# A change to a kernel

A Trainium2 kernel in Tile. Each change is traced through the code before it is run; then its result is given, and at the end why.

## The inputs

From the reference program:

~~~python
D_MODEL = 1024
BATCH = 1
SEQ = 1024
DEPTH = 1
HEAD_DIM = 64
NSA_HEADS = 8
NSA_KV = 2
NSA_REP = NSA_HEADS // NSA_KV
RWKV_HEADS = 8
NSA_WIDTH = NSA_HEADS * HEAD_DIM
RWKV_WIDTH = RWKV_HEADS * HEAD_DIM
MIX_WIDTH = NSA_WIDTH + RWKV_WIDTH
KV_WIDTH = NSA_KV * HEAD_DIM
ROPE_DIM = HEAD_DIM // 4
ROPE_THETA = 500000.0
CMP_BLOCK = 32
CMP_STRIDE = 16
CMP_HIDDEN = 256
SEL_BLOCK = 64
SEL_TOPK = 8
WINDOW = 512
Q_BLOCK = 128
DECAY_RANK = 64
ICLR_RANK = 64
RWKV_SHIFT_WIDTH = 3 * RWKV_WIDTH + DECAY_RANK + ICLR_RANK
IN_SIZES = (NSA_WIDTH, KV_WIDTH, KV_WIDTH, KV_WIDTH, KV_WIDTH, KV_WIDTH, KV_WIDTH,
            3 * NSA_HEADS, NSA_WIDTH, RWKV_SHIFT_WIDTH, RWKV_WIDTH)
IN_WIDTH = sum(IN_SIZES)
SCALE = HEAD_DIM ** -0.5
RMS_EPS = 1e-6
GN_EPS = 64e-5
NEG_INF = -1e30
FORCE_BONUS = 1e3
kernel_name = "hymba_nsa_rwkv7_hybrid"
_drawn_inputs = setup_inputs
def setup_inputs(seed: int = 0) -> dict:
    key = jax.random.key(seed)
    ks = jax.random.split(key, 24)
    f32 = jnp.float32
    def nrm(k, shape, scale):
        return jax.random.normal(k, shape, f32) * scale
    L = DEPTH
    return {
        "x": nrm(ks[0], (BATCH, SEQ, D_MODEL), 1.0),
        "norm_g": 1.0 + nrm(ks[1], (L, D_MODEL), 0.05),
        "w_in": nrm(ks[2], (L, D_MODEL, IN_WIDTH), D_MODEL ** -0.5),
        "cmp_pos_k": nrm(ks[3], (L, CMP_BLOCK, HEAD_DIM), 0.1),
        "cmp_w1_k": nrm(ks[4], (L, CMP_BLOCK * HEAD_DIM, CMP_HIDDEN), (CMP_BLOCK * HEAD_DIM) ** -0.5),
        "cmp_w2_k": nrm(ks[5], (L, CMP_HIDDEN, HEAD_DIM), CMP_HIDDEN ** -0.5),
        "cmp_pos_v": nrm(ks[6], (L, CMP_BLOCK, HEAD_DIM), 0.1),
        "cmp_w1_v": nrm(ks[7], (L, CMP_BLOCK * HEAD_DIM, CMP_HIDDEN), (CMP_BLOCK * HEAD_DIM) ** -0.5),
        "cmp_w2_v": nrm(ks[8], (L, CMP_HIDDEN, HEAD_DIM), CMP_HIDDEN ** -0.5),
        "shift_mu": jax.random.uniform(ks[9], (L, RWKV_SHIFT_WIDTH), f32),
        "decay_w0": jax.random.uniform(ks[10], (L, RWKV_WIDTH), f32, -4.0, 1.0),
        "decay_up": nrm(ks[11], (L, DECAY_RANK, RWKV_WIDTH), 0.1 * DECAY_RANK ** -0.5),
        "iclr_a0": nrm(ks[12], (L, RWKV_WIDTH), 0.5),
        "iclr_up": nrm(ks[13], (L, ICLR_RANK, RWKV_WIDTH), 0.5 * ICLR_RANK ** -0.5),
        "k_k": 0.85 + nrm(ks[14], (L, RWKV_WIDTH), 0.05),
        "k_a": 1.0 + nrm(ks[15], (L, RWKV_WIDTH), 0.05),
        "r_k": nrm(ks[16], (L, RWKV_WIDTH), 0.1),
        "gn_w": 1.0 + nrm(ks[17], (L, RWKV_WIDTH), 0.05),
        "gn_b": nrm(ks[18], (L, RWKV_WIDTH), 0.02),
        "w_out": nrm(ks[19], (L, MIX_WIDTH, D_MODEL), MIX_WIDTH ** -0.5),
        "final_g": 1.0 + nrm(ks[20], (D_MODEL,), 0.05),
    }
def setup_inputs(seed=0):
    import zlib
    import numpy as np
    out = dict(_drawn_inputs(seed))
    spreads = {}
    factors = {'cmp_pos_k': 8.0,
     'cmp_w1_k': 3.713,
     'cmp_w2_k': 3.753,
     'cmp_pos_v': 6.011,
     'decay_up': 8.0,
     'k_k': 6.378,
     'k_a': 2.952,
     'gn_w': 3.099,
     'gn_b': 7.681}
    for name, (base, spread) in spreads.items():
        noise = np.random.default_rng([zlib.crc32(name.encode()), seed]).standard_normal(out[name].shape)
        drawn = base * np.exp(spread * noise) if base else spread * noise
        out[name] = __import__('jax').numpy.asarray(drawn.astype(out[name].dtype))
    for name, factor in factors.items():
        out[name] = (out[name] * factor).astype(out[name].dtype)
    return out
~~~

## The kernel

This version passes the check below. Parts that the changes do not touch are left out, as marked.

~~~python
import math
from contextlib import ExitStack
import numpy as np
import concourse.bass as bass
import concourse.tile as tile
from concourse import mybir
from concourse.masks import make_identity
FT = mybir.dt.float32
FR = mybir.dt.float32r
BF = mybir.dt.bfloat16
I32 = mybir.dt.int32
AF = mybir.ActivationFunctionType
OP = mybir.AluOpType
# ... lines 14 to 16 left out
S = 1024
D = 1024
# ... lines 19 to 23 left out
def shape_constants():
# ... lines 25 to 28 left out
    inv = f32(500000.0) ** (-np.arange(half, dtype=f32) / f32(half))
# ... lines 30 to 63 left out
def trunk_kernel(ctx, tc, x, norm_g, w_in, cmp_pos_k, cmp_w1_k, cmp_w2_k, cmp_pos_v, cmp_w1_v,
# ... lines 65 to 67 left out
    V, A, G, T = nc.vector, nc.scalar, nc.gpsimd, nc.tensor
    def plain(a):
        return a.bitcast(FT) if a.dtype == FR else a
    def dma(o, i):
        return nc.sync.dma_start(plain(o), plain(i))
# ... lines 73 to 75 left out
    def pool(stack, name, side=None, space=None, bufs=1):
        kw = dict(name=name, bufs=bufs, reuse_waits="tile")
# ... lines 78 to 81 left out
        return stack.enter_context(tc.tile_pool(**kw))
    const = ctx.enter_context(tc.tile_pool(name="const", bufs=1, side="left"))
    small = ctx.enter_context(tc.tile_pool(name="small", bufs=2, side="left"))
    dram = ctx.enter_context(tc.tile_pool(name="dram", bufs=1, space=DRAM))
    proj_stack, start_stack, rwkv_stack, elem_stack = (ExitStack() for _ in range(4))
    pj = pool(proj_stack, "pj", "left")
# ... lines 88 to 90 left out
    def st(dt=FT, name="st"):
        return pj.tile([128, 512], dt, tag="st", name=name, bufs=3)
    def mm(o, l, r, start=True, stop=True):
        return T.matmul(o, l, r, start=start, stop=stop)
# ... lines 95 to 155 left out
        V.tensor_scalar(ii, v.bitcast(I32), 1, None, op0=OP.arith_shift_right)
# ... lines 157 to 173 left out
    dQ = dram.tile([512, S], FT, name="dQ")
    dU = dram.tile([128, 3, 512], FR, name="dU")
    dG = dram.tile([2, 40, S], FR, name="dG")
    dQH = dram.tile([512, S], FR, name="dQH")
    dQL = dram.tile([512, S], FR, name="dQL")
    dKH = [dram.tile([128, S], FR, name=f"dKH{b}") for b in range(2)]
    dKL = [dram.tile([128, S], FR, name=f"dKL{b}") for b in range(2)]
    dKC = [dram.tile([128, S], FT, name=f"dKC{b}") for b in range(2)]
    dKF = [dram.tile([128, S], FT, name=f"dKF{b}") for b in range(2)]
# ... lines 183 to 190 left out
    wv = w_in.rearrange("l (k p) c -> p (l k) c", p=128)
    gt = const.tile([128, 8, 24], FT, name="gt")
    def start_stage():
        sp = pool(start_stack, "start", "right")
# ... lines 195 to 201 left out
        wh, wl = [], []
        raws = []
        for q in range(4):
            dma(xts[q + 1], xr[q + 1])
            raw = sp.tile([128, 2, 280], FT, name=f"vr{q}")
# ... lines 207 to 215 left out
        for raw in raws:
# ... lines 217 to 223 left out
        for t in range(8):
            xt = xts[t]
# ... lines 226 to 241 left out
            pv = p.rearrange("p (k t) -> p k t", t=128)
            A.activation(hh[half][:, :, o], pv, AF.Copy)
            V.tensor_tensor(hl[half][:, :, o], pv, hh[half][:, :, o].bitcast(FT), op=OP.subtract)
        for t in range(8):
            half, o = t // 4, slice((t % 4) * 128, (t % 4) * 128 + 128)
            if t == 5:
                prepare_constants(prow)
                G.tensor_copy(pair01, pair)
            p = psJ("pv")
            for k in range(8):
                a, b = hh[half][:, k, o], hl[half][:, k, o]
                mm(p[:, :280], a, wh[k], start=(k == 0), stop=False)
                mm(p[:, :280], b, wh[k], start=False, stop=False)
                mm(p[:, :280], a, wl[k], start=False, stop=(k == 7))
            vs_ = st()
            A.activation(vs_[:, 0:256], p[:, 0:256], AF.Copy)
# ... lines 258 to 260 left out
        V.tensor_scalar(gt, gt, 0.5, 0.5, op0=OP.mult, op1=OP.add)
        up = sp.tile([128, 3, 512], FR, name="up")
        for i in range(2):
            A.activation(up[:, i, :], ups[i], AF.Copy)
            r = slice(i * 64, i * 64 + 64)
            G.tensor_tensor(up[r, 2, :], ups[i][r], up[r, i, :].bitcast(FT), op=OP.subtract)
        dma(dU, up)
        ar_ = sp.tile([40, 2, S], FT, name="augr")
        dma(ar_, aug.rearrange("b p t -> p b t"))
# ... lines 270 to 320 stand in the diff
        def through(self, name):
            last = [g.name for g in self.groups].index(name)
            while self.at < last or (self.at == last and self.gen is not None):
                self.step(1)
    def shifted(i, outs):
        last = []
        def use(p, half):
            mt = pj.tile([128, 513], FT, tag="mt", name="mt", bufs=1)
            if half == 0:
                G.memset(mt[:, 0:1], 0.0)
            else:
                G.tensor_copy(mt[:, 0:1], last[0])
            A.activation(mt[:, 1:513], p, AF.Copy, scale=mu(i))
            if half == 0:
                last.append(small.tile([128, 1], FT, tag="last", name="last"))
                G.tensor_copy(last[0], mt[:, 512:513])
            V.scalar_tensor_tensor(outs[half], p, omm(i), mt[:, 0:512], op0=OP.mult, op1=OP.add)
        return use
    wS = pj.tile([128, S], FR, name="wS")
    aS = pj.tile([128, S], FR, name="aS")
    up_f = {}
    state = [None]
    HP = [slice(0, 64), slice(64, 128)]
    OP_ = [slice(64, 128), slice(0, 64)]
    def r2(name, bufs, shape=(128, 512), dt=FT):
        return rw.tile(list(shape), dt, tag=name, name=name, bufs=bufs)
    def e2(name, bufs, shape=(128, 512)):
        return re.tile(list(shape), FT, tag=name, name=name, bufs=bufs)
    def s2t():
        return e2("s2", 5)
    def psb1(tag, bufs=1):
        return lambda name: rps.tile([128, 512], FT, tag=tag, name=name, bufs=bufs)
    psE, psB, psN, psC, psY = psb1("E"), psb1("B", 2), psb1("N"), psb1("C"), psb1("Y")
    def v3(t, n=64):
        return t.rearrange("p (c t) -> p c t", t=n)
    FI = (slice(0, 256), slice(256, 512))
    def wkv_load(n):
        fp, qd = n // 4, n % 4
        ts_ = slice(qd * 256, qd * 256 + 256)
        rkv = [e2("mix" + "rkv"[i], 2) for i in range(3)]
        for i in range(3):
            dma(rkv[i].rearrange("p (f t) -> p f t", f=2),
                dM[i].rearrange("f p t -> p f t")[:, 2 * fp:2 * fp + 2, ts_])
        if qd == 0:
            up_f[fp] = rw.tile([128, 3, 256], FR, tag="up", name="up", bufs=1)
            dma(up_f[fp], dU[:, :, fp * 256:fp * 256 + 256])
        U[n] = dict(rkv=rkv)
    def wkv_elementwise(n):
        fp, qd = n // 4, n % 4
        r, k, v = U[n]["rkv"]
        hs = slice(qd * 256, qd * 256 + 256)
        up = up_f[fp]
        sq = s2t()
        for fi in range(2):
            A.activation(sq[:, FI[fi]], k[:, FI[fi]], AF.Square, scale=kkc(2 * fp + fi))
        p = psE("pss")
        for c in range(4):
# ... lines 378 to 383 stand in the diff
        p = psE("pw")
        for fi in range(2):
            fs = slice(fi * 128, fi * 128 + 128)
            mm(p[:, FI[fi]], up[:, 0, fs], wS[:, hs], stop=False)
            mm(p[:, FI[fi]], up[0:64, 2, fs], wS[0:64, hs], start=False)
        cum = s2t()
        for fi in range(2):
# ... lines 391 to 401 stand in the diff
            mm(p[:, FI[fi]], up[:, 1, fs], aS[:, hs], stop=False)
            mm(p[:, FI[fi]], up[64:128, 2, fs], aS[64:128, hs], start=False)
        th = s2t()
        for fi in range(2):
            A.activation(th[:, FI[fi]], p[:, FI[fi]], AF.Tanh, bias=ha0(2 * fp + fi), scale=0.5)
        yield
        pn = psE("pn")
        for c in range(4):
            T.transpose(pn[:, c * 128:(c + 1) * 128], rn[:, c * 128:(c + 1) * 128], ident)
        kkn = s2t()
        for fi in range(2):
            V.scalar_tensor_tensor(kkn[:, FI[fi]], k[:, FI[fi]], kkc(2 * fp + fi), pn[:, FI[fi]],
# ... lines 414 to 438 stand in the diff
        U[n].update(ar=ar, bk=bk, PC=PC, v=v, dg=dg)
        yield
        p = psE("pbon")
        mm(p, ones2, rk)
        sv = s2t()
        V.tensor_tensor(sv, p, v, op=OP.mult)
        dma(dS[n], sv)
        yield
    def wkv_products(n):
        u = U[n]
        ar, bk, v = u["ar"], u["bk"], u["v"]
        g = [r2(f"g{e}", 3, (128, 8, 2, 64)) for e in range(2)]
        cr = r2("cr", 1, (128, 8, 32))
        dA = dram.tile([2, 2, 8, 32, 32], FT, tag="dA", name="dA", bufs=2)
        dT = dram.tile([2, 2, 8, 32, 32], FT, tag="dT", name="dT", bufs=2)
        for q in range(2):
            p = [psB("pp"), psB("pp")]
            for c in range(4):
                for e in range(2):
                    l = bk[HP[e], q * 4 + c, e:e + 2, :].rearrange("p a t -> p (a t)")
                    mm(p[e][:, c * 128:(c + 1) * 128], l, ar[HP[e], q * 4 + c, :, :])
            for e in range(2):
                V.tensor_tensor(g[e][:, q * 4:q * 4 + 4].rearrange("p c a t -> p c (a t)"),
                                p[e].rearrange("p (c t) -> p c t", t=128),
                                pair01.unsqueeze(1).to_broadcast([128, 4, 128]), op=OP.mult)
            yield
        b2 = bk[:, :, 0:2, :].rearrange("p c a t -> p c (a t)")
        V.tensor_tensor(b2, b2, u["PC"].unsqueeze(2).to_broadcast([128, 8, 128]), op=OP.mult)
        b3 = bk[64:128, :, 2, :]
        G.tensor_tensor(b3, b3, u["PC"][64:128].unsqueeze(2).to_broadcast([64, 8, 64]), op=OP.mult)
        for e in range(2):
# ... lines 470 to 473 left out
            dma(g[e][HP[e], :, 0, :], ar[HP[e], :, 0, :])
        la = r2("la", 1, (128, 32, 32))
        for q in range(4):
            dma(la[q * 32:(q + 1) * 32], dA.rearrange("e b c s t -> (e b c) s t"))
        lt = r2("lt", 1, (128, 8, 32))
        dma(lt.rearrange("p a b -> p (a b)"), misc[:, M_LANE:M_END])
        tmp = r2("ltmp", 1, (128, 80))
        tt = r2("tt", 2, (128, 8, 64))
        yield
        for e in range(2):
            G.memset(tt[e * 64 + 32:e * 64 + 64, :, 0:32], 0.0)
        for j in range(31):
            m, n = j // 4 + 1, 31 - j
            tv = tmp[:, :m * n].rearrange("p (m n) -> p m n", n=n)
            G.tensor_tensor(tv, la[:, j:j + 1, j + 1:].to_broadcast([128, m, n]),
                            lt[:, :m, j:j + 1].to_broadcast([128, m, n]), op=OP.mult)
            G.tensor_tensor(lt[:, :m, j + 1:], lt[:, :m, j + 1:], tv, op=OP.add)
# ... lines 491 to 497 left out
                    dT[e, b].rearrange("c s t -> s c t"))
        u.update(g=g, tt=tt, cr=cr)
        yield
    def wkv_values(n):
        u = U[n]
# ... lines 503 to 508 stand in the diff
                T.transpose(p[e][:, c * 64:(c + 1) * 64],
                            bk[HP[e], c, e:e + 2, :].rearrange("p a t -> p (a t)"), ident[HP[e], HP[e]])
        for e in range(2):
            A.activation(bt[e].rearrange("p a b -> p (a b)"), p[e], AF.Copy)
        yield
        p = psB("pvt")
        for c in range(8):
            for e in range(2):
                mm(p[OP_[e], c * 64:(c + 1) * 64], v[HP[e], c * 64:(c + 1) * 64], center[HP[e], HP[e]])
        for e in range(2):
            A.activation(x1[e][OP_[e]].rearrange("p a b -> p (a b)"), p[OP_[e]], AF.Copy)
        u.update(x1=x1, bt=bt)
        yield
    def wkv_inverse(n):
        u = U[n]
        tt, cr = u["tt"], u["cr"]
        t11 = r2("t11", 1, (128, 8, 32))
        for e in range(2):
            rows = slice(e * 64, e * 64 + 32)
            V.transpose(t11[rows], tt[rows, :, 0:32])
        yield
        p = psN("px")
        for c in range(8):
            for e in range(2):
                rows, orow = slice(e * 64, e * 64 + 32), slice(e * 64 + 32, e * 64 + 64)
                mm(p[orow, c * 32:(c + 1) * 32], cr[rows, c, :], t11[rows, c, :])
        xs = t11
        for e in range(2):
            orow = slice(e * 64 + 32, e * 64 + 64)
            A.activation(xs[orow].rearrange("p a b -> p (a b)"), p[orow, :256], AF.Copy)
        yield
        p = psN("pt12")
        for c in range(8):
            for e in range(2):
                rows, orow = slice(e * 64, e * 64 + 32), slice(e * 64 + 32, e * 64 + 64)
                mm(p[rows, c * 32:(c + 1) * 32], xs[orow, c, :], tt[orow, c, 32:64])
        for e in range(2):
            rows = slice(e * 64, e * 64 + 32)
            V.tensor_copy(tt[rows, :, 32:64], p[rows, :256].rearrange("p (c t) -> p c t", t=32))
        yield
    def wkv_chain(n):
# ... lines 550 to 558 stand in the diff
            pc = psC("pc")
            pv = pc[:, 0:384].rearrange("p (f w) -> p f w", w=192)
            z = small.tile([128, 2, 64], FT, tag="z", name="z", bufs=1)
# ... lines 562 to 568 stand in the diff
                   stop=False)
            yield
            for fi, e in pairs:
                mm(pv[HP[e], fi, 64:128], tt[HP[e], sl[fi], :], z[HP[e], fi, :])
            to, at_ = (x1, c + 1) if c < 3 else (U[n + 1]["x1"], 0) if qd < 3 else (None, 0)
            if to:
# ... lines 575 to 589 stand in the diff
                   stop=(fi == 1))
            if c == 3:
                sq, y = r2("nq", 1), r2("ny", 1)
                A.activation(sq, py, AF.Square)
                for fi in range(2):
                    A.activation(y[:, FI[fi]], py[:, FI[fi]], AF.Copy, scale=gnw(2 * fp + fi))
                u.update(sq=sq, y=y)
            yield
    def wkv_norm(n):
        u = U[n]
        fp, qd, sq, y = n // 4, n % 4, u["sq"], u["y"]
        p = psN("pvar")
        for c in range(4):
# ... lines 603 to 608 stand in the diff
        pn = psN("pyn")
        for c in range(4):
            T.transpose(pn[:, c * 128:(c + 1) * 128], rs[:, c * 128:(c + 1) * 128], ident)
        sv = r2("nq", 1)
        dma(sv, dS[n])
        V.tensor_tensor(y, y, pn, op=OP.mult)
        for fi in range(2):
            V.scalar_tensor_tensor(y[:, FI[fi]], y[:, FI[fi]], gnb(2 * fp + fi), sv[:, FI[fi]],
                                   op0=OP.add, op1=OP.add)
        dma(dY.rearrange("f p t -> p f t")[:, 2 * fp:2 * fp + 2, qd * 256:qd * 256 + 256],
            y.rearrange("p (f t) -> p f t", f=2))
        yield
    def silu2(dst):
        def use(p, half):
            o = st(name="silu")
            A.activation(o, p, AF.Tanh, scale=0.5)
            V.scalar_tensor_tensor(o, o, 1.0, p, op0=OP.add, op1=OP.mult)
            dma(dst[:, half * 512:half * 512 + 512], o)
        return use
    def split_out(scale, dfull, dh, dl, rows0):
        def use(p, half):
            hs = slice(half * 512, half * 512 + 512)
            a, ah, al = st(FT, "spa"), st(FR, "sph"), st(FR, "spl")
            A.activation(a, p, AF.Copy, scale=scale)
            A.activation(ah, a, AF.Copy)
            V.tensor_tensor(al, a, ah.bitcast(FT), op=OP.subtract)
            dma(dfull[rows0:rows0 + 128, hs], a)
            for e in range(2):
                r = slice(e * 64 + 16, e * 64 + 64)
# ... lines 638 to 641 left out
    def rotate(n, srcs, dhs, dls):
        rows = 16 * n
        ct, sn = c4([128, S], FT, "ropc"), c4([128, S], FT, "rops")
        for i, tb in enumerate((ct, sn)):
            dma(tb[:rows], rope[i:i + 1].to_broadcast([n, 16, S]))
        a, w = c4([128, S], FT, "ropa"), c4([128, S], FT, "ropw")
        per = n // len(srcs)
        for i, sr in enumerate(srcs):
            v = sr.rearrange("(h d) t -> h d t", d=64)
            dma(a[i * per * 16:(i + 1) * per * 16], v[:, 0:16, :])
            for h in range(per):
                o = (i * per + h) * 16
                dma(w[o:o + 8], v[h, 8:16, :])
                dma(w[o + 8:o + 16], v[h, 0:8, :])
        yield
        G.tensor_tensor(a[:rows], a[:rows], ct[:rows], op=OP.mult)
        G.tensor_tensor(w[:rows], w[:rows], sn[:rows], op=OP.mult)
        yield
        G.tensor_tensor(a[:rows], a[:rows], w[:rows], op=OP.add)
        h_, l_ = c4([128, S], FR, "roph"), c4([128, S], FR, "ropl")
        G.tensor_copy(h_[:rows], a[:rows])
        yield
        G.tensor_tensor(l_[:rows], a[:rows], h_[:rows].bitcast(FT), op=OP.subtract)
        for i in range(len(srcs)):
            for d, t in ((dhs[i], h_), (dls[i], l_)):
                dma(d.rearrange("(h d) t -> h d t", d=64)[:, 0:16, :],
                    t[i * per * 16:(i + 1) * per * 16])
        yield
    def compress(b, w1, w2):
        kc = []
        for g in range(2):
            k2 = c4([128, S], FT, "kc2")
            dma(k2[0:64, :], dKC[b][g * 64:g * 64 + 64, :])
            dma(k2[64:128, 0:1023], dKC[b][g * 64:g * 64 + 64, 1:1024])
            kc.append(k2.rearrange("p (b s) -> p s b", s=16))
        w1v = w1.rearrange("l (u p) c -> p (l u) c", p=128)
        w2t = cp.tile([128, 2, 64], FT, tag="w2", name="w2", bufs=1)
        dma(w2t, w2.rearrange("l (n p) d -> p (l n) d", p=128))
        s2 = cp.tile([128, 2, 126], FT, tag="cs2", name="cs2", bufs=1)
        def load(q):
            wt = c4([128, 4, 256], FT, "w1")
            dma(wt, w1v[:, q * 4:q * 4 + 4, :])
            return wt
        def pick(q):
# ... lines 686 to 702 stand in the diff
            wt = ready.pop(0)
            for u in range(4):
                for n in range(2):
                    mm(p[:, n * 126:n * 126 + 126], wt[:, u, n * 128:(n + 1) * 128],
                       xt[:, u].rearrange("p g b -> p (g b)"), start=(q == 0 and u == 0 and n == 0),
# ... lines 708 to 715 stand in the diff
        V.scalar_tensor_tensor(s2, s2, 1.0, p2, op0=OP.add, op1=OP.mult)
        yield
        p = psE("pcm2")
        if b == 0:
            G.memset(kcD, 0.0)
            for n in range(2):
                for e in range(2):
                    mm(p[e * 64:e * 64 + 64, :126], w2t[:, n, :], s2[:, n, :], start=(n == 0),
                       stop=(n == 1))
            for e in range(2):
                es = slice(e * 64, e * 64 + 64)
                A.activation(kcD[es, :, e, 0:63], p[es, :126].rearrange("p (g b) -> p g b", g=2),
                             AF.Copy, scale=0.5)
        else:
            V.memset(vc, 0.0)
            for n in range(2):
                for g in range(2):
                    mm(p[g * 64:g * 64 + 63, :64], s2[:, n, g * 63:g * 63 + 63], w2t[:, n, :],
                       start=(n == 0), stop=(n == 1))
            for g in range(2):
                A.activation(vc[g * 64:g * 64 + 63, :], p[g * 64:g * 64 + 63, :64], AF.Copy, scale=0.5)
        yield
    K1, K2, vt = {}, {}, []
    def load_keys(b):
        for g in range(2):
            gs = slice(g * 64, g * 64 + 64)
            k1 = ka.tile([128, S], FR, name=f"k1{b}{g}")
            dma(k1[0:64, :], dKH[b][gs, :])
            G.tensor_copy(k1[64:128, :], k1[0:64, :].bitcast(FT))
            K1[b, g] = k1
        for g in range(2):
            gs = slice(g * 64, g * 64 + 64)
            k2 = ka.tile([104, S], FR, name=f"k2{b}{g}")
# ... lines 749 to 755 left out
    def load_queries(i, n):
        L = {"n": n}
# ... lines 758 to 762 left out
        L["q1"] = aq.tile([128, 8, 128], FR, tag="q1", name="q1", bufs=2)
        dma(L["q1"][0:64], hv)
        dma(L["q1"][64:128], lv)
        for b in range(2):
            L["q2", b] = aq.tile([104, 8, 128], FR, tag="q2", name="q2", bufs=3)
            if n == 0:
                G.tensor_copy(L["q2", b][0:64], L["q1"][0:64].bitcast(FT))
            else:
                dma(L["q2", b][0:64], hv)
        return L
    def compressed(i, L):
        p = psM("pcs")
        mm(p, identb, cmb[:, i:i + 1, :].to_broadcast([128, 8, 64]), stop=False)
        for j in range(4):
            mm(p[:, j * 128:(j + 1) * 128], L["qt"][:, j, :],
# ... lines 778 to 781 left out
        V.tensor_reduce(m8, s8, axis=AX.X, op=OP.max)
        pe = h2("pc", 2, (128, 8, 64))
        V.tensor_tensor(pe, s8, m8.unsqueeze(2).to_broadcast([128, 8, 64]), op=OP.subtract)
        A.activation(pe, pe, AF.Exp)
        z8 = sm.tile([128, 8], FT, tag="z8", name="z8")
        V.tensor_reduce(z8, pe, axis=AX.X, op=OP.add)
        V.reciprocal(z8, z8)
        if i == 0:
            V.tensor_scalar(z8, z8, row31, None, op0=OP.mult)
        gv = gt[:, i, :].rearrange("p (h b) -> p h b", b=3)[:, :, 0]
        pw = h2("pc", 2, (128, 4, 2, 64))
# ... lines 793 to 799 stand in the diff
            b4 = sp[:, :, 0:64].rearrange("p g (j k) -> p g j k", k=4)
            im = sm.tile([128, 2, 16], FT, tag="im", name="im")
            hf_ = sm.tile([128, 2, 16], FT, tag="imh", name="imh")
            V.tensor_reduce(im, a4[:, :, :, 0:3], axis=AX.X, op=OP.add)
            V.tensor_tensor(hf_, a4[:, :, :, 3], b4[:, :, :, 3], op=OP.add)
            V.scalar_tensor_tensor(im, hf_, 0.5, im, op0=OP.mult, op1=OP.add)
            V.tensor_tensor(im, im, impb[:, (i - 4) * 16:(i - 3) * 16].unsqueeze(1)
                            .to_broadcast([128, 2, 16]), op=OP.add)
# ... lines 808 to 819 left out
        V.tensor_tensor(pw.rearrange("p r g c -> p g r c"), pe.rearrange("p (g r) c -> p g r c", g=2),
                        pg.rearrange("p (g r) -> p g r", g=2).unsqueeze(3)
                        .to_broadcast([128, 2, 4, 64]), op=OP.mult)
# ... lines 823 to 838 left out
    def row_max(i, b, L):
        k0 = span(i, b)
# ... lines 841 to 843 left out
        q1 = L["q1"]
# ... lines 845 to 880 left out
        V.tensor_tensor(L["q2", b][64:104], p[64:104, None, :128].to_broadcast([40, 8, 128]),
                        rowsel[64:104, :].unsqueeze(2).to_broadcast([40, 8, 128]), op=OP.mult)
        yield
    def row_max_pieces(i, b):
        k0 = span(i, b)
# ... lines 886 to 890 left out
    class Branch:
# ... lines 892 to 909 left out
        def values(self, kt):
            if kt == 0:
                self.po = psO("po")
            pr = self.pr.pop(kt)
            for g in range(2):
                mm(self.po[g * 64:g * 64 + 64, :], vt[self.b][:, self.k0 + kt, g * 64:g * 64 + 64],
                   pr[:, g * 512:(g + 1) * 512], start=(kt == 0), stop=(kt == self.nk - 1))
            if kt == 0:
                self.acc = pr
            else:
                s = a2("acc", 2, (128, 1024)) if kt == 1 else self.acc
                G.tensor_tensor(s, self.acc, pr, op=OP.add)
                self.acc = s
            if kt == self.nk - 1:
                self.ps = a2("pos", 1)
                A.activation(self.ps, self.po, AF.Copy)
# ... lines 926 to 963 left out
    def load_w_out():
        wn = w_out.rearrange("l (n x) c -> (l n) x c", x=512)
        for k in (4, 5, 6, 7, 0, 1, 2, 3):
            raw = f4([128, D], FT, "wor")
            if k < 4:
                for g in range(2):
                    r0 = g * 256 + k * 64
# ... lines 971 to 991 left out
        G.tensor_tensor(yr, yr, sr, op=OP.mult)
        A.activation(yr, yr, AF.Copy, scale=0.5)
        split_mix(i, 4, yr)
    def output(i, tags=(0, 0)):
        mh, ml = mix[i]
        xt = f4([128, D], FT, "xt")
# ... lines 998 to 1037 left out
    def g_wda():
        ts = [None, None]
        sh = shifted(12, ts)
        def use(p, half):
            t = ts[half] = st()
            sh(p, half)
            hs = slice(half * 512, half * 512 + 512)
            lo = st(FR)
            A.activation(t[0:64], t[0:64], AF.Tanh)
            for r, o, d in ((HP[0], HP[1], wS), (HP[1], HP[0], aS)):
                A.activation(d[r, hs], t[r], AF.Copy)
                V.tensor_tensor(lo[r], t[r], d[r, hs].bitcast(FT), op=OP.subtract)
                dma(d[o, hs], lo[r])
        return Group("wda", [(C_WD, 128, 0)], use)
    def g_gr(f):
        return Group(f"gr{f}", [(C_GR + f * 128, 128, 0)], silu2(dSR[f]))
    def g_kc(b):
        def use(p, half):
            a = st(name="kca")
            A.activation(a, p, AF.Copy)
            dma(dKC[b][:, half * 512:half * 512 + 512], a)
        return Group(f"kc{b}", [((C_KC, C_VC)[b], 128, 0)], use)
    def g_k(b):
        return Group(("ks", "kw")[b], [((C_KS, C_KW)[b], 128, 0)], split_out(1.0, dKF[b], dKH[b], dKL[b], 0))
    def g_q(r):
        return Group(f"q{r}", [(C_Q + r * 128, 128, 0)], split_out(0.125, dQ, dQH, dQL, r * 128))
    def g_gn(r):
        return Group(f"gn{r}", [(C_GN + r * 64, 64, 0), (C_GN + 256 + r * 64, 64, 64)], silu2(dSG[r]))
    groups = ([g_wda()] + [g_rkv(f, i) for f in range(4) for i in range(3)] + [g_kc(0), g_kc(1)]
              + [g_k(0), g_k(1)] + [g_q(r) for r in range(4)] + [g_gn(r) for r in range(4)]
# ... lines 1068 to 1078 stand in the diff
            for _ in gen:
                pass
    def weave(n, sides, quota):
        chain = wkv_chain(n)
        for j in range(12):
            with tc.high_priority(offset=200000):
                next(chain)
            filler.step(quota // 2)
            for gen in sides.get(j, ()):
                piece(gen)
            filler.step(quota - quota // 2)
        whole(chain)
# ... lines 1091 to 1095 left out
    cmp_stack = ExitStack()
    def c4(shape, dt, name):
        return cp.tile(shape, dt, tag="c4", name=name, bufs=6)
    def load_masks():
        for h, (m, src) in enumerate(((maskb.rearrange("p a b -> p (a b)"), 0),
                                      (cmb.rearrange("p a b -> p (a b)"), L_CM))):
            lc = st(name="lc")
            dma(lc, late[:, src:src + 512])
            G.tensor_copy(m, lc)
    def open_keys():
        nonlocal cp
        elem_stack.close()
        cp = pool(cmp_stack, "cp", "right")
    cp = None
    filler.through("v1")
    wkv_load(0)
    wkv_load(1)
# ... lines 1113 to 1184 stand in the diff
    sm = pool(ctx, "sm", "right", bufs=2)
    ps = pool(ctx, "ps2", "right", PSUM)
    def psb(tag, bufs):
        return lambda name: ps.tile([128, 512], FT, tag=tag, name=name, bufs=bufs)
    psT, psS, psM = psb("T", 2), psb("S", 2), psb("M", 2)
    PEQ = {mybir.EngineType.PE}
    nmt = [[ka.tile([128, 104], FT, name=f"nm{b}{j}") for j in range(2)] for b in range(2)]
    for b in range(2):
        for j in range(2):
            G.memset(nmt[b][j][:, 0:96], 0.0)
# ... lines 1195 to 1197 left out
    G.memset(ones64, 1.0)
    keep = ka.tile([128, L_END - L_IMP], FT, name="keep")
    impb, row31, rowsel = keep[:, 0:64], keep[:, 64:65], keep[:, 65:73]
    aq_stack = ExitStack()
    aq = pool(aq_stack, "aq", "right")
    def h2(name, bufs, shape=(128, 512)):
        return aq.tile(list(shape), FT, tag=name, name=name, bufs=bufs)
    TILES = (1, 5, 4, 3, 6, 2, 7, 0)
    with tc.manual_schedule(engines=PEQ):
        L = load_queries(TILES[0], 0)
# ... lines 1208 to 1212 left out
        comp, rm0, rm1 = compressed(TILES[0], L), row_max(TILES[0], 0, L), row_max(TILES[0], 1, L)
        filler.step(36)
        for gen, n in ((comp, 10), (rm0, 5), (rm0, 5), (comp, 5), (rm0, 5), (rm0, 5), (comp, 5),
                       (rm1, 5), (rm1, 5), (rm1, 5), (rm1, 5), (rm0, 8), (rm1, 0)):
            next(gen)
            filler.step(n)
        for gen in (comp, rm0, rm1):
# ... lines 1220 to 1222 left out
    at = pool(ctx, "at", "left")
# ... lines 1224 to 1227 left out
        return pso.tile([128, 512], FT, tag="P", name=name, bufs=1)
    def a2(name, bufs, shape=(128, 512)):
        return at.tile(list(shape), FT, tag=name, name=name, bufs=bufs)
    def f4(shape, dt, name):
        return at.tile(shape, dt, tag="f4", name=name, bufs=2)
    def w4(shape, dt, name):
        return at.tile(shape, dt, tag="w4", name=name, bufs=16)
# ... lines 1235 to 1237 left out
    class Side:
        def __init__(self):
            self.pieces = []
        def add(self, gen, n, start=0.0, stop=1.0):
            for k in range(n):
                self.pieces.append((start + (stop - start) * (k + 0.5) / n, len(self.pieces), gen))
        def at(self, gen, steps, nk):
# ... lines 1245 to 1251 left out
    def run(br, side):
        for kt in range(br.nk):
            br.scores(kt)
            late_values.append((br, kt))
            side.emit((kt + 0.6) / br.nk)
            if len(late_values) > 1:
                u, k = late_values.pop(0)
                u.values(k)
            side.emit((kt + 1) / br.nk)
    before = None
    wout = load_w_out()
    with tc.manual_schedule(engines=PEQ):
        for n, i in enumerate(TILES):
# ... lines 1265 to 1268 left out
            for b in range(2):
                side = Side()
# ... lines 1271 to 1288 left out
            L = L1
# ... lines 1290 to 1302 left out
def kernel(**inputs):
# ... lines 1304 to 1308 left out
    for name in _INS + _CONST:
        a = np.ascontiguousarray(given[name])
        arrays[f"in_{name}_dram"] = a
        args.append(nc.dram_tensor(f"in_{name}_dram", a.shape, mybir.dt.from_np(a.dtype),
                                   kind="ExternalInput").ap())
    for i, (shape, dtype) in enumerate(_OUTS):
        dt = mybir.dt.from_np(np.dtype(dtype))
        args.append(nc.dram_tensor(f"out_{i}_dram", shape, dt, kind="ExternalOutput").ap())
# ... lines 1317 to 1321 left out
~~~

## The check

Each version is built for the chip and then run in the instruction-level simulator with its race detector on. The run must end, and the outputs must be finite and agree with the reference within bounds. A version can fail by a data race, a semaphore race, a deadlock, NaN or inf, wrong values, a read of memory that it has not written, or a refusal by the build. The simulator fills memory that was never written with NaN and refuses most reads of bytes that still belong to an earlier tile. Tile gives a tile its slot at its first write; tiles of one tag take their slots in the order in which the code first writes them, while other ready work may be reordered; a deadlock over slots is found when the kernel is built.

## Change 1, to the kernel above

~~~diff
--- before.py
+++ after.py
@@ -270,51 +270,65 @@
         ag = sp.tile([40, 2, S], FR, name="aug")
         A.activation(ag, ar_, AF.Copy)
         dma(dG.rearrange("b p t -> p b t"), ag)
-    def load_w(pieces, name, q):
-        ks = slice(4 * q, 4 * q + 4)
-        raw = pj.tile([128, 4, 128], FT, tag="wr", name=name + "r", bufs=1)
-        for src, n, dst in pieces:
-            dma(raw[:, :, dst:dst + n], wv[:, ks, src:src + n])
-        wh = pj.tile([128, 4, 128], FR, tag="wh", name=name + "h", bufs=3)
-        wl = pj.tile([128, 4, 128], FR, tag="wl", name=name + "l", bufs=3)
-        A.activation(wh, raw, AF.Copy)
-        V.tensor_tensor(wl, raw, wh.bitcast(FT), op=OP.subtract)
-        return wh, wl
+    def behind(later, earlier):
+        if earlier is not None:
+            tc.add_manual_dep(later.ins, earlier.ins.name,
+                              mybir.DependencyInfo(mybir.DependencyClass.Sync,
+                                                   mybir.DependencyReason.DATA), reason="buffer")
+        return later
     class Group:
         def __init__(self, name, pieces, use):
             self.name, self.pieces, self.use, self.w = name, pieces, use, []
-        def load(self, n):
-            while len(self.w) < n:
-                self.w.append(load_w(self.pieces, self.name, len(self.w)))
+        def fetch(self, q, after=None):
+            ks = slice(4 * q, 4 * q + 4)
+            self.raw = pj.tile([128, 4, 128], FT, tag="wr", name=self.name + "r", bufs=1)
+            for src, n, dst in self.pieces:
+                behind(dma(self.raw[:, :, dst:dst + n], wv[:, ks, src:src + n]), after)
+        def split(self, after=None):
+            wh = pj.tile([128, 4, 128], FR, tag="wh", name=self.name + "h", bufs=3)
+            wl = pj.tile([128, 4, 128], FR, tag="wl", name=self.name + "l", bufs=3)
+            behind(A.activation(wh, self.raw, AF.Copy), after)
+            self.w.append((wh, wl))
+            return behind(V.tensor_tensor(wl, self.raw, wh.bitcast(FT), op=OP.subtract), after)
         def run(self):
             for half in range(2):
                 p = psJ("p_" + self.name)
                 for k in range(8):
                     wh, wl = (t[:, k % 4, :] for t in self.w[k // 4])
                     a, b = hh[half][:, k, :], hl[half][:, k, :]
-                    mm(p, wh, a, start=(k == 0), stop=False)
-                    yield
-                    mm(p, wl, a, start=False, stop=False)
-                    yield
-                    mm(p, wh, b, start=False, stop=(k == 7))
+                    yield mm(p, wh, a, start=(k == 0), stop=False)
+                    yield mm(p, wl, a, start=False, stop=False)
+                    ins = mm(p, wh, b, start=False, stop=(k == 7))
                     if k == 7:
                         self.use(p, half)
-                    yield
+                    yield ins
     class Filler:
         def __init__(self, groups):
-            self.groups, self.at, self.gen = groups, -1, None
+            self.groups, self.at, self.gen, self.i, self.cut = groups, -1, None, 0, None
+        def weights(self, ins):
+            if self.at + 1 == len(self.groups):
+                return
+            g = self.groups[self.at + 1]
+            if self.i == 2:
+                g.fetch(0, self.cut)
+            elif self.i == 22:
+                g.fetch(1, g.split(ins))
+            elif self.i == 40:
+                self.cut = g.split(ins)
         def step(self, n):
             while n and self.at < len(self.groups):
                 if self.gen is None:
                     self.at += 1
                     if self.at == len(self.groups):
                         return
-                    self.groups[self.at].load(2)
-                    for g in self.groups[self.at + 1:self.at + 2]:
-                        g.load(1)
-                    self.gen = self.groups[self.at].run()
+                    if self.at == 0:
+                        for q in range(2):
+                            self.groups[0].fetch(q)
+                            self.cut = self.groups[0].split()
+                    self.gen, self.i = self.groups[self.at].run(), 0
                 try:
-                    next(self.gen)
+                    self.weights(next(self.gen))
+                    self.i += 1
                     n -= 1
                 except StopIteration:
                     self.gen = None
@@ -378,6 +392,7 @@
             mm(p[:, 2 * c:2 * c + 2], sq[:, c * 128:(c + 1) * 128], mi[:, 0:128:64])
         ss = small.tile([128, 8], FT, tag="kss", name="kss")
         V.tensor_scalar(ss, p[:, :8], 1e-24, None, op0=OP.max)
+        yield
         rn = s2t()
         rsqrt(small, ss, 8, "krs", v3(rn))
         yield
@@ -391,11 +406,11 @@
             A.activation(cum[:, FI[fi]], p[:, FI[fi]], AF.Tanh, bias=hw0(2 * fp + fi), scale=0.5)
         V.tensor_scalar(cum, cum, -0.5 * DECAY, -0.5 * DECAY, op0=OP.mult, op1=OP.add)
         V.tensor_tensor_scan(cum, rst, cum, 0.0, op0=OP.mult, op1=OP.add)
+        yield
         P = s2t()
         A.activation(P, cum, AF.Exp)
         iP = s2t()
         A.activation(iP, cum, AF.Exp, scale=-1.0)
-        yield
         p = psE("pa_")
         for fi in range(2):
             fs = slice(fi * 128, fi * 128 + 128)
@@ -414,25 +429,28 @@
                                    op0=OP.mult, op1=OP.mult)
         ar = r2("ar", 3, (128, 8, 2, 64))
         bk = e2("bk", 1, (128, 8, 3, 64))
-        kk3, P3, iP3, th3 = v3(kkn), v3(P), v3(iP), v3(th)
+        kk3, P3, iP3 = v3(kkn), v3(P), v3(iP)
         V.scalar_tensor_tensor(ar[:, :, 0, 1:], kk3[:, :, 1:], -1.0, P3[:, :, :63],
                                op0=OP.mult, op1=OP.mult)
         A.activation(ar[:, :, 0, 0:1], kk3[:, :, 0:1], AF.Copy, scale=-1.0)
+        G.tensor_tensor(ar[:, :, 1, :], v3(r), P3, op=OP.mult)
+        yield
+        th3 = v3(th)
         V.scalar_tensor_tensor(kkn, th, 1.0, kkn, op0=OP.add, op1=OP.mult)
         V.scalar_tensor_tensor(bk[:, :, 0, :], kk3, 0.5, iP3, op0=OP.mult, op1=OP.mult)
         for fi in range(2):
             V.tensor_scalar(th[:, FI[fi]], th[:, FI[fi]], ka2(2 * fp + fi), ka1(2 * fp + fi),
                             op0=OP.mult, op1=OP.add)
         G.tensor_tensor(th, th, k, op=OP.mult)
+        A.activation(bk[64:128, :, 2, :], bk[64:128, :, 0, :], AF.Copy)
+        yield
         V.tensor_tensor(bk[:, :, 1, :], th3, iP3, op=OP.mult)
-        A.activation(bk[64:128, :, 2, :], bk[64:128, :, 0, :], AF.Copy)
-        G.tensor_tensor(ar[:, :, 1, :], v3(r), P3, op=OP.mult)
+        PC = small.tile([128, 8], FT, tag="PC", name="PC", bufs=4)
+        V.tensor_copy(PC, P3[:, :, 63])
         rk = s2t()
         for fi in range(2):
             V.scalar_tensor_tensor(rk[:, FI[fi]], r[:, FI[fi]], rkc(2 * fp + fi), th[:, FI[fi]],
                                    op0=OP.mult, op1=OP.mult)
-        PC = small.tile([128, 8], FT, tag="PC", name="PC", bufs=4)
-        V.tensor_copy(PC, P3[:, :, 63])
         dg = r2("dg", 3, (128, 8, 64))
         G.tensor_tensor(dg, id2.unsqueeze(1).to_broadcast([128, 8, 64]),
                         PC.unsqueeze(2).to_broadcast([128, 8, 64]), op=OP.mult)
@@ -503,6 +521,9 @@
         bk, v = u["bk"], u["v"]
         x1 = [r2(f"x1{e}", 2, (128, 8, 64)) for e in range(2)]
         bt = [r2(f"bt{e}", 2, (128, 8, 64)) for e in range(2)]
+        if n % 4 == 0:
+            for e in range(2):
+                G.memset(x1[e][HP[e], 0:8:4, :], 0.0)
         p = [psB("pbt"), psB("pbt")]
         for c in range(8):
             for e in range(2):
@@ -550,9 +571,6 @@
         u = U[n]
         fp, qd = n // 4, n % 4
         g, x1, bt, tt, ar, dg = (u[k] for k in ("g", "x1", "bt", "tt", "ar", "dg"))
-        if qd == 0:
-            for e in range(2):
-                G.memset(x1[e][HP[e], 0:8:4, :], 0.0)
         py = psY("py")
         pairs = [(fi, e) for fi in range(2) for e in range(2)]
         for c in range(4):
@@ -562,7 +580,7 @@
             sl = (c, 4 + c)
             for fi, e in pairs:
                 mm(pv[HP[e], fi, 0:64], g[e][:, sl[fi], 0, :], x1[e][:, sl[fi], :])
-            V.tensor_copy(z, pv[:, :, 0:64])
+            gate["V"] = V.tensor_copy(z, pv[:, :, 0:64])
             for fi, e in pairs:
                 o = slice(sl[fi] * 64, sl[fi] * 64 + 64)
                 mm(py[HP[e], o], x1[e][HP[e], sl[fi], :], ar[HP[e], sl[fi], 1, :], start=(fi == 0),
@@ -575,15 +593,15 @@
                 for fi, e in pairs:
                     mm(pv[HP[e], fi, 128:192], dg[HP[e], sl[fi], :], x1[e][HP[e], sl[fi], :],
                        start=(fi == 0), stop=False)
-            V.tensor_copy(x1[0][HP[0], c:8:4, :], pv[HP[0], :, 64:128])
-            A.activation(x1[1][HP[1], c:8:4, :], pv[HP[1], :, 64:128], AF.Copy)
+            gate["V"] = V.tensor_copy(x1[0][HP[0], c:8:4, :], pv[HP[0], :, 64:128])
+            gate["A"] = A.activation(x1[1][HP[1], c:8:4, :], pv[HP[1], :, 64:128], AF.Copy)
             yield
             if to:
                 for fi, e in pairs:
                     mm(pv[HP[e], fi, 128:192], bt[e][:, sl[fi], :], x1[e][:, sl[fi], :],
                        start=False, stop=(fi == 1))
-                V.tensor_copy(to[0][HP[0], at_:8:4, :], pv[HP[0], :, 128:192])
-                A.activation(to[1][HP[1], at_:8:4, :], pv[HP[1], :, 128:192], AF.Copy)
+                gate["V"] = V.tensor_copy(to[0][HP[0], at_:8:4, :], pv[HP[0], :, 128:192])
+                gate["A"] = A.activation(to[1][HP[1], at_:8:4, :], pv[HP[1], :, 128:192], AF.Copy)
             for fi, e in pairs:
                 o = slice(sl[fi] * 64, sl[fi] * 64 + 64)
                 mm(py[HP[e], o], x1[e][:, sl[fi], :], g[e][:, sl[fi], 1, :], start=False,
@@ -603,6 +621,7 @@
             mm(p[:, 2 * c:2 * c + 2], sq[:, c * 128:(c + 1) * 128], mi[:, 0:128:64])
         vv = small.tile([128, 8], FT, tag="yss", name="yss")
         V.tensor_scalar(vv, p[:, :8], 1.0 / 64, 64e-5, op0=OP.mult, op1=OP.add)
+        yield
         rs = r2("nq", 1)
         rsqrt(small, vv, 8, "yrs", v3(rs))
         yield
@@ -686,17 +705,13 @@
             xt = cp.tile([128, 4, 2, 63], FT, tag="xc", name="xc", bufs=1)
             uh, o = q // 2, (q % 2) * 8
             pos = cols[:, 41 + 16 * b + 4 * q:45 + 16 * b + 4 * q]
-            for g in range(2):
-                V.tensor_tensor(xt[:, :, g, :], kc[g][:, o:o + 8:2, uh:uh + 63],
-                                pos.unsqueeze(2).to_broadcast([128, 4, 63]), op=OP.add)
+            for g, en in enumerate((V, G)):
+                en.tensor_tensor(xt[:, :, g, :], kc[g][:, o:o + 8:2, uh:uh + 63],
+                                 pos.unsqueeze(2).to_broadcast([128, 4, 63]), op=OP.add)
             return xt
-        yield
-        ready = [load(0)]
-        yield
-        ready.append(load(1))
+        ready = [load(q) for q in range(4)]
         yield
         xt = pick(0)
-        ready.append(load(2))
         yield
         p = psE("pcm")
         for q in range(4):
@@ -708,8 +723,6 @@
                        stop=(q == 3 and u == 3 and n == 1))
             if q < 3:
                 xt = pick(q + 1)
-                if q == 0:
-                    ready.append(load(3))
                 yield
         p2 = p[:, 0:252].rearrange("p (n c) -> p n c", n=2)
         A.activation(s2, p2, AF.Tanh, scale=0.5)
@@ -793,7 +806,7 @@
         if i >= 4:
             V.tensor_tensor(pe, pe, z8.unsqueeze(2).to_broadcast([128, 8, 64]), op=OP.mult)
             sp = sm.tile([128, 2, 68], FT, tag="sp", name="sp")
-            V.memset(sp[:, :, 0:4], 0.0)
+            tc.keep_in_program_order(V.memset(sp[:, :, 0:4], 0.0))
             V.tensor_reduce(sp[:, :, 4:68], pe.rearrange("p (g r) c -> p g c r", g=2),
                             axis=AX.X, op=OP.add)
             a4 = sp[:, :, 4:68].rearrange("p g (j k) -> p g j k", k=4)
@@ -1068,11 +1081,15 @@
               + [g_gr(r) for r in range(4)])
     groups = {g.name: g for g in groups}
     filler = Filler([groups[n] for n in
-                     ("wda r0 r1 k0 k1 v0 v1 kc0 kc1 r2 k2 r3 k3 v2 v3 ks kw q0 q1 q2 q3 "
+                     ("wda r0 r1 k0 k1 v0 v1 r2 k2 r3 k3 v2 v3 kc0 kc1 ks kw q0 q1 q2 q3 "
                       "gn1 gn0 gn2 gn3 gr0 gr1 gr2 gr3").split()])
     U = {}
+    gate = {}
     def piece(gen):
-        with tc.high_priority(offset=100000):
+        with ExitStack() as s_:
+            s_.enter_context(tc.high_priority(offset=100000))
+            for ins in gate.values():
+                s_.enter_context(tc.issue_after(ins.ins))
             return next(gen, None)
     def whole(gen):
         with tc.high_priority(offset=100000):
@@ -1113,72 +1130,83 @@
     whole(wkv_elementwise(0))
     whole(wkv_products(0))
     whole(wkv_values(0))
-    filler.through("kc0")
+    filler.through("r2")
     whole(wkv_elementwise(1))
-    filler.through("kc1")
+    filler.through("k2")
     prod = wkv_products(1)
     whole(prod)
-    filler.through("r2")
+    filler.through("r3")
     whole(wkv_inverse(0))
-    filler.through("k2")
+    filler.through("k3")
     load_masks()
-    with tc.manual_schedule(engines={mybir.EngineType.PE, mybir.EngineType.Pool}):
+    E = mybir.EngineType
+    with tc.manual_schedule(engines={E.PE, E.Pool}):
         keys = []
+        nxt_elem = wkv_load(2) or wkv_elementwise(2)
+        def call(f):
+            f()
+            yield
         for n in range(8):
             sides = {}
             def side(gen, *steps):
                 for j in steps:
                     sides.setdefault(j, []).append(gen)
+            elem = nxt_elem
+            if n < 7:
+                side(wkv_values(n + 1), 0, 1)
+                inv = wkv_inverse(n + 1)
+            if n < 6:
+                side(elem, *((0, 1, 2, 3, 3, 4, 5, 8) if n == 0 else (0, 1, 2, 3, 4, 5, 8)))
+            if 0 < n < 7:
+                side(prod, 0, 1, 2, 3, 4, 5)
             if n > 0:
-                side(wkv_norm(n - 1), 0, 3)
-            if 0 < n < 7:
-                side(prod, 0, 1, 2, 3, 4, 5, 6)
+                side(wkv_norm(n - 1), 0, 2, 4)
+            if n < 6:
+                prod = wkv_products(n + 2)
+                side(prod, 6, 7, 7, 10, 11)
+            if n < 5:
+                def ahead(n=n):
+                    if n == 1:
+                        filler.through("v3")
+                    wkv_load(n + 3)
+                nxt_elem = wkv_elementwise(n + 3)
+                side(call(ahead), 6)
+                side(nxt_elem, 11)
             if n < 7:
-                side(wkv_values(n + 1), 0, 1, 1)
-                side(wkv_inverse(n + 1), 9, 10, 11)
-            if n < 6:
-                if n == 2:
-                    filler.through("v3")
-                wkv_load(n + 2)
-                elem = wkv_elementwise(n + 2)
-                prod = wkv_products(n + 2)
-                side(elem, 0, 1, 2, 3, 8)
-                side(prod, 6, 7, 7, 11)
+                side(inv, 9, 10, 11)
             if n == 6:
-                filler.through("q3")
-                def first():
-                    open_keys()
-                    keys.append(rotate(4, dKF, dKH, dKL))
-                    next(keys[0])
-                    keys.append(compress(0, cmp_w1_k, cmp_w2_k))
-                    next(keys[1])
-                    yield
+                side(call(open_keys), 1)
+                def comp(b, w1, w2):
+                    keys.append(compress(b, w1, w2))
+                    next(keys[-1])
+                def rot(*a):
+                    keys.append(rotate(*a))
+                    next(keys[-1])
                 def nxt(k):
-                    next(keys[k])
-                    yield
-                def new(g):
-                    keys.append(g)
-                    next(g)
-                    yield
-                side(first(), 1)
-                for k, j in ((0, 4), (0, 5), (1, 5), (0, 6), (1, 6), (1, 7), (1, 8), (1, 9), (1, 10),
-                             (1, 11)):
-                    side(nxt(k), j)
+                    side(call(lambda: next(keys[k])), j)
+                side(call(lambda: comp(0, cmp_w1_k, cmp_w2_k)), 1)
+                for j in (4, 6, 7, 8, 9, 10):
+                    nxt(0)
+                side(call(lambda: comp(1, cmp_w1_v, cmp_w2_v)), 9)
+                j = 11
+                nxt(1)
             if n == 7:
-                side(nxt(1), 0)
-                side(new(rotate(8, [dQ], [dQH], [dQL])), 0)
-                side(new(compress(1, cmp_w1_v, cmp_w2_v)), 1)
-                for k, j in ((3, 2), (2, 3), (3, 3), (2, 4), (3, 4), (2, 5), (3, 5), (3, 6), (3, 7),
-                             (3, 8), (3, 9)):
-                    side(nxt(k), j)
+                for j in (0, 1, 2, 3, 4):
+                    nxt(1)
+                side(call(lambda: rot(4, dKF, dKH, dKL)), 1)
+                for j in (5, 6, 7):
+                    nxt(2)
+                side(call(lambda: (filler.through("q3"), rot(8, [dQ], [dQH], [dQL]))), 4)
+                for j in (8, 9, 10):
+                    nxt(3)
             weave(n, sides, (7, 7, 7, 8, 8, 8, 7, 7)[n])
         for g in keys:
             assert next(g, None) is None
         norm = wkv_norm(7)
         next(norm)
-        filler.step(6)
         next(norm)
-        whole(norm)
+        filler.step(12)
+        next(norm)
     cmp_stack.close()
     rwkv_stack.close()
     ka = pool(ctx, "ka", "right")
~~~

### Trace

1. Hunks in order.
 - `load_w` becomes `Group.fetch`/`split` with `behind` edges. Tags `wr` (bufs=1), `wh`/`wl` (bufs=3). `Filler.weights` acts at i = 2, 22 and 40.
 - `wkv_elementwise`: yields added and moved; `ar`, `bk`, `PC` and `rk` writes reordered. Tags `s2` (5), `bk` (1), `ar` (3), PSUM tag `E`.
 - `wkv_values` takes over the `x1` memset from `wkv_chain`. `gate` records chain copies.
 - `wkv_norm`: one more yield (`nq`, bufs=1).
 - `compress`: all four `w1` loads in the first piece; `pick` splits its adds over V and G. Tags `c4` (6), `xc` (1), `w2` (1).
 - `compressed`: a memset is kept in program order.
 - `piece` adds `tc.issue_after`; the filler order changes.
 - The main weave is rescheduled: elementwise, products, loads, compress, rotate.

2. Filler. A group yields 2 × 8 × 3 = 48 matmuls, i = 0 to 47. For the first group, `fetch(q)` and `split()` run for q = 0, 1, giving `wh` slots 0 and 1. At i=22 the next group's first split takes slot 2. At i=40 the second split needs slot 0, whose last read is half 1, k=3, at i = 24+11 = 35. In the next group, i=22 takes slot 1 (finished) and i=40 takes slot 2 (read until its i=35). `g.fetch(1, g.split(ins))` evaluates the split first, so `self.raw` is still piece 0. The slots close. Each `behind` edge names an earlier-traced instruction, so it points backwards.

3. Elementwise count. Yields follow `ss`, `rn`, the scan, `th`, the `ar` product, the `bk` copy, `U[n].update`, and the `dS` write: 8. At n=0 the steps are `(0, 1, 2, 3, 3, 4, 5, 8)`, 8 pieces. Later gens get one piece at step 11 and seven at `(0, 1, 2, 3, 4, 5, 8)`, again 8. Piece 7 falls at step 5, so `U[n+2]` has `ar`, `bk` and `PC` before `wkv_products(n + 2)` starts at step 6.

4. Do early loads overwrite live tiles? `wkv_load(n+3)` at step 6 reuses the `mix` slot of n+1, whose `v` is last read by `wkv_values(n+1)` at step 1. At n=1, `wkv_load(4)` replaces `up` (bufs=1). Elementwise(3) reads `up` in pieces 3 and 4, steps 1 and 2 of n=1. `filler.through("v3")` runs first, so the `dM` rows of f=2, 3 are written. `bk` is written at step 4, after values(n+1) transposes it at step 0. The `s2` slots: in the code `th` is first written after `sq`'s last reader, `kkn` after `rn`'s, `rk` after `cum`'s and `sv` after `P`'s. This closes.

5. Products give 5 pieces plus 6, the same total of 11 as 4 plus 7. The `tt` memset is in piece 4, now at step 10. `tt` has bufs=2, so it needs chain(n)'s `tt`, last read by the matmul after the first yield of c=3, which the chain runs at step 10. `weave` runs `next(chain)` before the sides, so that read is earlier. Closed.

6. Norm has 3 yields and steps `0, 2, 4`; the tail calls `next(norm)` three times. `nq` is rewritten by the next chain only at j=11. The `x1` memset for n%4 == 0 writes the same rows and columns as before, in values(n), ahead of the chain that reads them.

7. `piece` gates: `gate` holds chain copies already traced, so those edges also point backwards. `call(f)` runs `f` on its one `next`. `nxt` looks up `side` and `j` when called, so indices are current.

8. Compress yields now: after the loads, after `pick(0)`, three in the q loop, after `s2`, at the end: 7. compress(0): step 1, then 4, 6, 7, 8, 9, 10. compress(1): steps 9 and 11 of n=6, then 0 to 4 of n=7. Its `w2` DMA (bufs=1, step 9) precedes in code the read of the old `w2t` at step 10. Does that lock? The DMA is on the sync queue, outside `engines={E.PE, E.Pool}`, and no PE or Pool instruction up to step 10 needs the new `w2t`. It can wait.

9. Rotate slots, tag `c4`, bufs=6. At n=7, `rot(4, ...)` runs at step 1, with its pieces 2, 3, 4 at `for j in (5, 6, 7): nxt(2)`. `rot(8, ...)` piece 1 runs at step 4, with its pieces 2, 3, 4 at 8, 9, 10. compress(1) makes its last `c4` accesses at steps 2 and 3, so all six slots pass to the rotates.
 First writes in code order:
 - step 1: `ct`, `sn`, `a`, `w` of rotate(4);
 - step 4: `ct'`, `sn'`, `a'`, `w'` of rotate(8);
 - step 6: `h_` of rotate(4), by `G.tensor_copy(h_[:rows], a[:rows])`;
 - step 7: `l_` of rotate(4), by `G.tensor_tensor(l_[:rows], a[:rows], h_[:rows].bitcast(FT), ...)`.

10. Filling by hand.
 - `ct`, `sn`, `a`, `w`, `ct'`, `sn'` take six slots; `a'` waits.
 - Step 5 on Pool multiplies `a` by `ct` and `w` by `sn`. `ct` and `sn` are released, and `a'` and `w'` take them.
 - Step 6 on Pool adds `w` into `a`, releasing `w`; `h_` takes that slot.
 - Step 7 needs a slot for `l_`. Live are `a`, `h_`, `ct'`, `sn'`, `a'`, `w'`: six of six.

11. Can one be freed without `l_`? `a` is read by the `l_` subtraction itself and by no later instruction that could free it sooner. `h_` is also read by that subtraction. `ct'` and `sn'` are released by rotate(8)'s multiplies at step 8, `w'` by its add at step 9, `a'` later still, all `G` instructions. Pool keeps program order in this block, so they cannot pass the `l_` write. Could `l_` take its slot before `a'` and `w'`? No: tiles of one tag are first written in code order, and theirs come at step 4. The cycle is `l_` → slot → rotate(8) multiply → Pool order → `l_`.

12. Cross-check against the old schedule. There rotate(8)'s `l_` also met a full tag, with `a`, `h_`, two `kc2` and three `w1` tiles contending. However, a `w1` tile was freed by a PE matmul fed by V-only picks, which Pool did not hold back. The mechanism therefore accepts that one and not this: here every release needed is behind `l_` on Pool. In n=6 and the earlier part of n=7, compress picks on G precede the rotate multiplies on Pool, so those places are free of the cycle.

13. Ranking. Filler, elementwise, products and early loads close. The overlap of the two rotates over six `c4` slots is a certain cycle, independent of timing, which slot allocation meets while building. The forecast is a deadlock reported by the build.

Verdict before the run: it deadlocks (chance of passing: 4 in 100).

### Result

The version deadlocked.

~~~text
DeadlockException: Deadlock detected!
Tile ropl_6362 (needed by I-6388, InstTensorTensor from kernel.py::683) is waiting for a slot of tag 'c4' of pool 'cp' (bufs=6); all of that tag's slots are held by ropa_6166, ropa_6300, ropc_6296, roph_6361, rops_6297, ropw_6301.
If the tiles on a line above must be live at the same time, raise bufs= for their tag or give some of them another tag.
  line 1345, in kernel: with tile.TileContext(nc, schedule_with_timeline_sim=True) as tc:
~~~

## Trying a fix

Steps 10 and 11 found this. `ropl_6362`, needed by I-6388, is rotate(4)'s `l_`; `ropa_6166` and `roph_6361` are its `a` and `h_`; `ropc_6296`, `rops_6297`, `ropa_6300` and `ropw_6301` are rotate(8)'s. Repair: trace rotate(8)'s first writes after `l_`, keeping `bufs=6`.

~~~diff
--- before.py
+++ after.py
@@ -1197,5 +1197,5 @@
                 for j in (5, 6, 7):
                     nxt(2)
-                side(call(lambda: (filler.through("q3"), rot(8, [dQ], [dQH], [dQL]))), 4)
+                side(call(lambda: (filler.through("q3"), rot(8, [dQ], [dQH], [dQL]))), 7)
                 for j in (8, 9, 10):
                     nxt(3)
~~~

Step 7 lists rotate(4)'s fourth piece first, so `l_` gets its slot before rotate(8) writes. The new `ct`, `sn` and `a` take free slots, `w` follows the old `a`, and the multiplies at step 8 free two for `h_` and `l_`. `keys[3]` exists before step 8. By quota, 1008 filler yields are reached within n=5, so `through("q3")` is already satisfied. Numerics and later edges, never yet run, remain the risk. Chance of passing: 82 in 100.

The patched version passed the check.

The run confirms that `l_`, once traced before rotate(8)'s first writes, gets its slot, and that steps 8 to 10 work unchanged with rotate(8)'s loads traced later; the patched version was not run on a chip. The patch cures the fault. It gives up tracing rotate(8)'s loads as early as step 4; the rest of the change stays, though no run tested its hunks alone.

## Why change 1 failed

The rule comes from the message, which shows every slot of the tag held, and from the code's Pool order: under `manual_schedule`, a Pool write cannot wait for a slot that is freed only after that write itself or a later Pool instruction has run. Before the change, `rotate(4, ...)` finished in n=6, and `rotate(8, ...)` began in n=7, so in code order the two were never interleaved.

On a chip. The build stops while the instructions are being ordered, so no program exists and nothing reaches a chip.

The trace in hindsight. The forecast of a deadlock was right. Steps 9 to 11 decided it: the six tiles they list as live are the holders in the message, and the waiting tile is rotate(4)'s `l_`. The message also bears out step 11's answer that `l_` could not go before a' and w': both hold a slot. The patched version passed with the filler, elementwise and products hunks untouched, so those did not hide a second fault that the check finds.

Step 12 undercounts with "a `w1` tile was freed by a PE matmul". In the old order a, `h_`, two `kc2` and three `w1` already make seven, so `l_` is the eighth, and two `w1` tiles must be freed first, by the q=0 and q=1 matmuls. Both are fed by V-only picks, so its conclusion stands.

Step 5 rests partly on left-out lines of the products loop.

To carry over. When two generators that draw on one tag are interleaved on an engine kept in program order, list first writes and last reads in trace order and check that no tile waits while every slot of the tag is released only after the waiting write itself or a later instruction of that engine.
